# A change to a kernel

A Trainium2 kernel in raw Bass. Each change is traced through the code before it is run; then its result is given, and at the end why.

## The inputs

From the reference program:

~~~python
D_MODEL = 1024
BATCH = 1
SEQ = 512
DEPTH = 1
DEC_BATCH = 8
DEC_SEQ = 8
PAST_LEN = 2048
PAGE_SIZE = 128
N_HEADS = 8
HEAD_DIM = 128
HD_ATT = N_HEADS * HEAD_DIM
ATT_SCALE = HEAD_DIM ** -0.5
N_IDX_HEADS = 8
IDX_DIM = 64
IDX_SCALE = IDX_DIM ** -0.5 * N_IDX_HEADS ** -0.5
TOPK_MAX = 256
Q_BLOCK = 32
N_BUCKETS = 32
MAX_DISTANCE = 128
CHUNK = 128
SG_GROUPS = 8
SG_GROUP_DIM = 128
D_SG = SG_GROUPS * SG_GROUP_DIM
D_FF = 2816
CONV_W = 3
EPS = 1e-6
IN_SPLIT_SIZES = (HD_ATT, HD_ATT, HD_ATT, N_IDX_HEADS * IDX_DIM, N_IDX_HEADS, IDX_DIM, D_SG, D_SG, D_MODEL, D_MODEL)
W_IN_COLS = sum(IN_SPLIT_SIZES)
kernel_name = 'hybrid_dsa_gmlp_convffn_step'
_drawn_inputs = setup_inputs
def setup_inputs(seed: int = 0) -> dict:
    key = jax.random.key(seed)
    ks = jax.random.split(key, 24)
    f32 = jnp.float32
    n_pages = PAST_LEN // PAGE_SIZE
    n_used = DEC_BATCH * n_pages
    n_phys = n_used + n_used // 4
    def nrm(k, shape, scale=1.0):
        return jax.random.normal(k, shape, f32) * scale
    page_table = jax.random.permutation(ks[6], n_phys)[:n_used].reshape(DEC_BATCH, n_pages).astype(jnp.int32)
    return {
        'x_prompt': nrm(ks[0], (BATCH, SEQ, D_MODEL)),
        'x_sample': nrm(ks[1], (DEC_BATCH, DEC_SEQ, D_MODEL)),
        'cache_k': nrm(ks[2], (DEPTH, n_phys, PAGE_SIZE, N_HEADS, HEAD_DIM)),
        'cache_v': nrm(ks[3], (DEPTH, n_phys, PAGE_SIZE, N_HEADS, HEAD_DIM)),
        'cache_idx_k': nrm(ks[4], (DEPTH, n_phys, PAGE_SIZE, IDX_DIM)),
        'state_ffn_conv': nrm(ks[5], (DEPTH, DEC_BATCH, CONV_W - 1, 2 * D_FF)),
        'page_table': page_table,
        'rel_bias': nrm(ks[7], (N_BUCKETS, N_HEADS), 0.5),
        'norm_mix_g': 1.0 + nrm(ks[8], (DEPTH, D_MODEL), 0.05),
        'w_in': nrm(ks[9], (DEPTH, D_MODEL, W_IN_COLS), D_MODEL ** -0.5),
        'sg_norm_g': 1.0 + nrm(ks[10], (DEPTH, D_SG), 0.05),
        'sg_w_s': nrm(ks[11], (DEPTH, SG_GROUPS, CHUNK, CHUNK), CHUNK ** -0.5),
        'sg_b': 1.0 + nrm(ks[12], (DEPTH, SG_GROUPS, CHUNK), 0.05),
        'w_branch_a': nrm(ks[13], (DEPTH, HD_ATT, D_MODEL), HD_ATT ** -0.5),
        'w_branch_b': nrm(ks[14], (DEPTH, D_SG, D_MODEL), D_SG ** -0.5),
        'w_out': nrm(ks[15], (DEPTH, D_MODEL, D_MODEL), D_MODEL ** -0.5),
        'norm_ffn_g': 1.0 + nrm(ks[16], (DEPTH, D_MODEL), 0.05),
        'w_up': nrm(ks[17], (DEPTH, D_MODEL, 2 * D_FF), D_MODEL ** -0.5),
        'ffn_conv_w': nrm(ks[18], (DEPTH, CONV_W, 2 * D_FF), CONV_W ** -0.5),
        'ffn_conv_b': nrm(ks[19], (DEPTH, 2 * D_FF), 0.01),
        'w_down': nrm(ks[20], (DEPTH, D_FF, D_MODEL), D_FF ** -0.5),
        'norm_final_g': 1.0 + nrm(ks[21], (D_MODEL,), 0.05),
    }
def setup_inputs(seed=0):
    import zlib
    import numpy as np
    out = dict(_drawn_inputs(seed))
    spreads = {}
    factors = {'sg_b': 3.138, 'ffn_conv_b': 8.0}
    for name, (base, spread) in spreads.items():
        noise = np.random.default_rng([zlib.crc32(name.encode()), seed]).standard_normal(out[name].shape)
        drawn = base * np.exp(spread * noise) if base else spread * noise
        out[name] = jnp.asarray(drawn.astype(out[name].dtype))
    for name, factor in factors.items():
        out[name] = (out[name] * factor).astype(out[name].dtype)
    return out
~~~

## The kernel

This version passes the check below. Parts that the changes do not touch are left out, as marked.

~~~python
import math
from contextlib import ExitStack
import numpy as np
import concourse.bass as bass
from concourse import mybir
F32 = mybir.dt.float32
F32R = mybir.dt.float32r
I32 = mybir.dt.int32
ALU = mybir.AluOpType
ACT = mybir.ActivationFunctionType
AX_X = mybir.AxisListType.X
P = 128
D = 1024
KT = D // P
TP = 512
NB_, NS = 8, 8
TS = NB_ * NS
T = TP + TS
HALF = T // 2
R = 5
# ... lines 21 to 26 left out
NCOL = NPG * PAGE
HKEY = PAST // 2 + NS
FF = 2816
FB = FF // P
TOPK_P, TOPK_S = 128, 256
EPS = 1e-6
# ... lines 33 to 35 left out
MARK = -3.4028234663852886e38
# ... lines 37 to 89 left out
def hybrid_kernel(nc, x_prompt, x_sample, cache_k, cache_v, cache_idx_k, state_ffn_conv, page_table, rel_bias,
# ... lines 91 to 98 left out
    side_scr = {k: nc.dram_tensor(f"{k}_scratch", (P, KT, T), F32, kind="Internal").ap() for k in ('ga', 'gb', 'su')}
# ... lines 100 to 103 left out
        def add(self, *name):
            self.slots[name] = (self.fills, self.fills % self.banks, self.fills // self.banks)
            self.fills += 1
# ... lines 107 to 109 left out
        def add(self, *name, at=None):
            at = self.at if at is None else at
            self.slots[name] = (at, self.uses[at])
            self.uses[at] += 1
            self.at = 1 - at
    single, pair = Singles(4), Pairs()
# ... lines 116 to 135 left out
    for place in places:
        n = quota(place)
        whole = place[:3] if place[0] == 'K' else place
# ... lines 139 to 223 left out
    for a in range(2):
        single.add('rms', 1, a)
    for f in range(FB):
        pair.add('up', f, 0)
        pair.add('up', f, 1)
    for c in range(8):
# ... lines 230 to 240 stand in the diff
        n = len(chunk_list)
        slot_value[n % NW] += 16 * loads
# ... lines 243 to 250 left out
    for i in range(4):
        add_chunk(('v', i), 1, ('v', i, R - 1))
# ... lines 253 to 264 left out
    for c, kh in DOWN:
        add_chunk(('dn', c, kh), 1, ('dn', c))
    ctx = ExitStack()
    with ctx:
        def at(name, off, words, dt=F32, rows=P):
            return nc.alloc_sbuf_tensor_at(name, [rows, words], dt, offset=ARENA + 4 * off)
        def blocks(a, n):
            return a.rearrange("p (n c) -> p n c", n=n)
        BLK = KT * T
# ... lines 274 to 280 left out
        o_x = o_xl + BLK
        o_r1 = o_x + BLK
        o_r2 = o_r1 + 9728
        o_sr = o_r2 + 4608
        o_r3 = o_sr + NCOL
# ... lines 286 to 288 left out
        ST = at("ST", o_st, 120)
        VT = at("VT", o_vt, 200)
        ones = at("ones", o_ones, P)
# ... lines 292 to 294 left out
        W = [at(f"W{i}", o_w + 2048 * i, 2048) for i in range(NW)]
        WL = [at(f"WL{i}", o_w + 2048 * i, 2048, F32R) for i in range(NW)]
        WH = [at(f"WH{i}", o_wh + 2048 * i, 2048, F32R) for i in range(NH)]
        R1 = at("R1", o_r1, 9728)
        R2 = at("R2", o_r2, 4608)
        SR = at("SR", o_sr, NCOL)
        R3 = at("R3", o_r3, 7424)
        RB = at("RB", o_rb, 2048)
# ... lines 303 to 306 left out
        class Act:
            def __init__(self, name, hi, lo, n=KT):
                self.whole = blocks(at(name, lo, n * T)[:, :], n)
                self.hi = blocks(at(name + "_hi", hi, n * T, F32R)[:, :], n)
                self.lo = blocks(at(name + "_lo", lo, n * T, F32R)[:, :], n)
            def hi_block(self, k):
                return self.hi[:, k, :]
            def lo_block(self, k):
                return self.lo[:, k, :]
            def whole_block(self, k):
                return self.whole[:, k, :]
        xn1 = Act("xn1", o_xh, o_xl)
# ... lines 319 to 332 stand in the diff
        GA = [[at(f"G{i}{s}", o, 2 * T * n, d) for i, (o, n) in enumerate(((o_r1, NG), (o_xh, FB - NG)))]
              for s, d in (("", F32), ("_hilo", F32R))]
        o_conv = o_r1 + 2 * T * NG
        CV = at("CV", o_conv, 4752)
        RSF = at("RSF", o_conv + 4752, T)
        STH = at("STH", o_tmp, 1496)
        STG = at("STG", o_tmp, 2 * T)
        KNEW = blocks(STG[:, 128:640], H)
        stage = [STG[:, T * i:T * i + T] for i in range(2)]
        def gated(f, part):
            g, i = (0, f) if f < NG else (1, f - NG)
            return GA[1][g][:, 2 * T * i + T * part:2 * T * i + T * part + T]
# ... lines 345 to 350 left out
        ident = const('ident')
# ... lines 352 to 358 left out
        IKPAD = blocks(R2[:, 2880:3904], 2)
# ... lines 360 to 369 left out
        TMP32 = blocks(ST[:, 64:96], 4)
        IWC = ST[:, 96:100]
# ... lines 372 to 378 stand in the diff
        BT = blocks(RB[:, 0:2048], H)
        qT = blocks(R2[:, :], H)
        V = blocks(R1[:, 0:4096], 4)
        kT = blocks(R1[:, 4096:8704], H)
        Vn = R1[:, 8704:9728]
# ... lines 384 to 387 left out
        ring = [R1[:, 1024 * i:1024 * i + 1024] for i in range(8)]
        LS = blocks(R2[:, 0:2 * NCOL], 2)
        OS = [blocks(R2[:, 256 * i:256 * i + 256], 2) for i in range(2)]
        MG = SR
        QN = blocks(R1[:, 8192:8704], H)
        NBd = [R2[:, 4352:4608], at("NBd1", o_ikw, 256)[:, :]]
# ... lines 394 to 396 left out
        KH = [R1[:, 2048 * i:2048 * i + 2048] for i in range(4)]
        KTB = [blocks(a, 2) for a in (RB[:, 0:2048], R3[:, 0:2048], R3[:, 2048:4096])]
        SV = blocks(R1[:, 4608:9728], 5)
# ... lines 400 to 403 left out
        BD = blocks(R3[0:TS, 4096:4608], 8)
        TMPS = [SR[:, 576 * i:576 * i + 576] for i in range(2)]
# ... lines 406 to 417 stand in the diff
        RC = [ST[:, 36 + 16 * i:40 + 16 * i] for i in range(2)]
        SS = ST[:, 60:65]
# ... lines 420 to 422 left out
        def S_(name):
            if name not in sems:
                sems[name] = ctx.enter_context(nc.semaphore(name))
            return sems[name]
        single_filled = S_("single_filled")
# ... lines 428 to 435 left out
        def bank(*n):
            return PS[:, 4 + single.slots[n][1], :]
        def pbank(*n):
            return PS[:, 2 * pair.slots[n][0]:2 * pair.slots[n][0] + 2, :]
# ... lines 440 to 443 left out
        def filled(e, *n):
            if n in single.slots:
                e.wait_ge(single_filled, single.slots[n][0] + 1)
            else:
                at, use = pair.slots[n]
                e.wait_ge(pair_filled[at], use + 1)
        def drained(e, *n):
            if n in single.slots:
                e.wait_ge(single_drained[single.slots[n][1]], single.slots[n][2] + 1)
            else:
                at, use = pair.slots[n]
                e.wait_ge(pair_drained[at], use + 1)
        def claim(e, *n):
            if n in single.slots:
                _, k, use = single.slots[n]
                if use:
                    e.wait_ge(single_drained[k], use)
            else:
                k, use = pair.slots[n]
                if use:
                    e.wait_ge(pair_drained[k], use)
        def drains(*n):
            return single_drained[single.slots[n][1]] if n in single.slots else pair_drained[pair.slots[n][0]]
        def width(r):
            return P if r < 4 else TS
# ... lines 469 to 500 left out
        def split_low(e, *name):
            n, c = chunks[name][0], chunk_words(name)
            e.wait_ge(S_("high_ready"), n + 1)
            e.tensor_tensor(WL[n % NW][:, 0:c], W[n % NW][:, 0:c], WH[n % NH][:, 0:c].bitcast(F32),
                            ALU.subtract).then_inc(low_count[name][0], 1)
# ... lines 506 to 540 left out
        def load_keys(e, G, n):
            key_freed(e, G, n)
            kp, a = n // 2, n % 2
            e.indirect_dma_start(out=KH[(n + 2) % 4], out_offset=None,
# ... lines 545 to 550 stand in the diff
            def load_chunk(name):
                n = chunks[name][0]
                slot = n % NW
# ... lines 554 to 556 left out
                dst = blocks(W[slot][:, :], KT)
                if kind in ('iq', 'q', 'k', 'v', 'sv', 'su', 'gb', 'ga'):
                    c = COL[kind] + 256 * i
                    sp.dma_start(dst, w_in_v[:, :, c:c + 256]).then_inc(weights_in[slot], 16)
                elif kind == 'ikw':
                    d = W[slot][:, 0:576].rearrange("p (k c) -> p k c", k=KT)
# ... lines 563 to 573 left out
                else:
                    c, kh = name[1:]
# ... lines 576 to 579 left out
            for r in range(R):
                src = x_prompt[0, P * r:P * r + P, :] if r < 4 else x_sample.rearrange("b s d -> (b s) d")
                sp.dma_start(XL[0:width(r), r, :], src).then_inc(S_(f"x_in{r}"), 16)
# ... lines 583 to 598 left out
            for s in range(16):
# ... lines 600 to 604 left out
                if s == 7:
# ... lines 606 to 608 left out
                    sp.dma_start(x_scr[0], xT0).then_inc(S_("x_out"), 16)
# ... lines 610 to 660 left out
            sp.dma_start(SRAW[:, 0:5, :], raw[0:640, :].rearrange("(r p) c -> p r c", p=P)).then_inc(S_("state_in"), 16)
            sp.dma_start(SRAW[0:64, 5, :], raw[640:704, :]).then_inc(S_("state_in"), 16)
            for i in (2, 3):
                load_chunk(('out', i))
            for f in range(FB):
                load_chunk(('up', f))
                if f == 2:
                    drained(sp, 'out', 7)
                    drained(sp, 'out', 6)
                    sp.dma_start(x_scr[1], xT1).then_inc(S_("x_out"), 16)
            for c, kh in DOWN[:2]:
                load_chunk(('dn', c, kh))
            filled(sp, 'up', FB - 1, 1)
            sp.dma_start(xT2, x_scr[1]).then_inc(S_("x_back_ffn"), 16)
            for c, kh in DOWN[2:]:
                load_chunk(('dn', c, kh))
            sp.wait_ge(S_("conv_rows"), 1)
            filled(sp, 'ho', 1)
            drained(sp, 'ho', 1)
            sp.dma_start(conv_prompt[0].rearrange("o w (f c) -> (o w f) c", c=P), CO[0:88, 0, :])\
                .then_inc(S_("stored_sp"), 16)
# ... lines 682 to 692 stand in the diff
        def _(pool):
            steps = [0]
            def link(ins):
                steps[0] += 1
                ins.then_inc(S_("pool_step"), 1)
                pool.wait_ge(S_("pool_step"), steps[0])
# ... lines 699 to 701 left out
            pool.memset(ones[:, :], 1.0).then_inc(S_("ones_set"), 1)
# ... lines 703 to 738 left out
            pool.dma_start(ik_prompt[0, 0].rearrange("(r p) d -> p r d", p=P), IKWT[:, 0:4, 0:64])\
                .then_inc(S_("stored_pool"), 16)
            pool.dma_start(ik_sample[0].rearrange("b s d -> (b s) d"), IKWT[0:TS, 4, 0:64])\
                .then_inc(S_("stored_pool"), 16)
# ... lines 743 to 748 left out
            for r in range(R):
                drained(pool, 'kt', r, 1)
                drained(pool, 'kt', r, 0)
                dst = (k_prompt[0, 0, P * r:P * r + P].rearrange("p h d -> p (h d)") if r < 4
                       else k_sample[0].rearrange("b s h d -> (b s) (h d)"))
                pool.dma_start(dst, KO[r % 2][0:width(r), :]).then_inc(S_(f"k_stored{r % 2}"), 16)
# ... lines 755 to 793 left out
            pool.wait_ge(S_("stored_pool"), 32)
# ... lines 795 to 811 left out
            pool.dma_start(sgv_sample[0].rearrange("b s d -> (b s) d"), SV[0:TS, 4, :]).then_inc(S_("stored_pool"), 16)
            pool.wait_ge(S_("su_back"), 16)
            for g in range(8):
                drained(pool, 'sgs', g)
                pool.tensor_tensor(obT[:, g, :], obT[:, g, :], TMPS[g % 2], ALU.mult).then_inc(S_("ob_whole"), 1)
            for c in range(8):
                drained(pool, 'wb', c)
                pool.tensor_tensor(mT[:, c, :], mT[:, c, :], TMPS[c % 2], ALU.add)\
                    .then_inc(S_("merged"), 1)
# ... lines 821 to 827 stand in the diff
            filled(pool, 'rms', 1, 1)
            pool.wait_ge(S_("stored_pool"), 48)
            for i in range(2):
                for k in range(2):
                    link(pool.memset(HPb[i][k][:, 0:2], 0.0))
            drained(pool, 'state', 1)
            for f in range(FB):
                for k in range(2):
                    fb = FB * k + f
                    hp = HPb[f % 2][k]
                    smp = hp[:, 514:594].rearrange("p (b c) -> p b c", b=8)
                    if f >= 2:
                        pool.wait_ge(S_("act_whole"), f - 1)
# ... lines 841 to 843 left out
                for k in range(2):
                    fb = FB * k + f
                    hp = HPb[f % 2][k]
                    smp = hp[:, 514:594].rearrange("p (b c) -> p b c", b=8)
                    drained(pool, 'up', f, k)
# ... lines 849 to 851 left out
                last.then_inc(S_("conv_rows"), 1)
            squares_sum(2)
        @block.tensor
        def _(pe):
            def done(ins, *n):
                ins.then_inc(single_filled if n in single.slots else pair_filled[pair.slots[n][0]], 1)
            def split(name, width, nk=KT):
                n = chunks[name][0]
                pe.wait_ge(*low_count[name])
                return (blocks(WH[n % NH][:, 0:nk * width], nk), blocks(WL[n % NW][:, 0:nk * width], nk))
            def products(out, wts, cols, x, k, n, tokens, first, last):
                hi, lo = wts
# ... lines 864 to 873 stand in the diff
                        last = products(ptile(*name)[0:m, a, :], wts, cols, x, k, k,
                                        slice(HALF * a, HALF * a + HALF), k == 0, k == KT - 1)
                done(last, *name)
            def column(c):
# ... lines 878 to 886 stand in the diff
                    if k == 0:
                        claim(pe, 'rms', i, a)
                    last = pe.matmul(bank('rms', i, a)[:, 0:HALF], ones[:, :], SQ[i][:, k, HALF * a:HALF * a + HALF],
                                     start=(k == 0), stop=(k == KT - 1))
                    if k == KT - 1:
                        done(last, 'rms', i, a)
            def row_tile(kind, c, r, first=0, last=KT):
                hi, lo = split((kind, c), 256)
                if first == 0:
                    claim(pe, kind, c, r)
                out, t = pbank(kind, c, r)[0:width(r), 0, 0:256], slice(P * r, P * r + width(r))
                for k in range(first, last):
                    pe.matmul(out, xn1.hi_block(k)[:, t], hi[:, k, :], start=(k == 0), stop=False)
# ... lines 900 to 903 left out
            def column_tile(kind, c, first=0, last=2 * KT):
                wts = split((kind, c // 2), 256)
# ... lines 906 to 939 left out
            for m in range(4):
                project3(('iq', m), split(('iq', m // 2), 256), column(m), xn1,
                         (lambda k: pe.wait_ge(S_("xn_ready"), k + 1)) if m == 0 else None)
# ... lines 943 to 1032 left out
            for h in range(H + 1):
# ... lines 1034 to 1036 left out
                if h:
                    drained(pe, 'pt', h - 1, 3)
# ... lines 1039 to 1052 left out
            for G in range(2):
# ... lines 1054 to 1091 left out
                for b in range(4):
                    claim(pe, 'o', G, b)
                    for kp in range(NPG):
# ... lines 1095 to 1102 left out
                        for u in range(2):
                            for j in range(4):
                                h = 4 * u + j
                                last = pe.matmul(bank('o', G, b)[32 * j:32 * j + 32, HD * u:HD * u + HD],
                                                 PTs[:, u, kp, 32 * j:32 * j + 32], page[:, HD * h:HD * h + HD],
                                                 start=(kp == 0 and u == 0), stop=(kp == NPG - 1),
                                                 skip_group_check=True)
# ... lines 1110 to 1142 left out
            for c in range(8):
                project3(('wb', c), split(('wb', c // 2), 256), column(c), ob,
                         (lambda k: pe.wait_ge(S_("ob_split"), k + 1)) if c == 0 else None)
            for c in range(8):
                project3(('out', c), split(('out', c // 2), 256), column(c), mg,
                         (lambda k: pe.wait_ge(S_("mg_split"), k + 1)) if c == 0 else None)
                if c == 0:
                    pe.wait_ge(S_("state_in"), 32)
                    for q in range(2):
                        claim(pe, 'state', q)
                        for i in range(4 if q == 0 else 2):
                            n = 64 if (q, i) == (1, 1) else P
# ... lines 1155 to 1167 stand in the diff
                    claim(pe, 'dn', c)
                for a in range(2):
                    out, t = ptile('dn', c)[:, a, :], slice(HALF * a, HALF * a + HALF)
                    for k in range(11):
                        n = 11 * kh + k
# ... lines 1173 to 1175 left out
                        pe.matmul(out, hi[:, k, :], gated(n, 1)[:, t], start=False, stop=False)
                        last = pe.matmul(out, lo[:, k, :], gated(n, 0)[:, t], start=False, stop=(n == FB - 1))
                if kh == 0:
# ... lines 1179 to 1184 stand in the diff
                    pe.wait_ge(S_("conv_rows"), FB)
                    for q in range(2):
                        claim(pe, 'ho', q)
                        for i in range(4 if q == 0 else 3):
                            n = 4 * q + i
                            src = HCP if n == 0 else HCS[:, P * (n - 1):min(P * n, 704)]
# ... lines 1191 to 1206 stand in the diff
                n, value = chunks[name]
                act.wait_ge(weights_in[n % NW], value)
                if n >= NH:
                    chunk_used(act, n - NH)
# ... lines 1211 to 1219 stand in the diff
                act.activation(RS[i], RS[i], ACT.Sqrt).then_inc(S_("rms_root"), 1)
            def high(x, k, ready, value, signal):
                act.wait_ge(S_(ready), value)
                act.activation(x.hi_block(k), x.whole_block(k), ACT.Copy).then_inc(S_(signal), 1)
            after = split_after(split_high)
            def side_tile(*tile):
# ... lines 1226 to 1231 left out
                if kind == 'sv':
                    n = width(tile[2])
                    dst, src = stage[i % 2][0:n, 0:256], pbank(*tile)[0:n, 0, 0:256]
                    out = sv_scr[tile[2], 0:n, 256 * c:256 * c + 256]
                else:
                    dst, src, out = halves(stage[i % 2]), ptile(*tile), side_scr[kind][:, c, :]
# ... lines 1238 to 1240 left out
                act.dma_start(out, dst if kind == 'sv' else stage[i % 2]).then_inc(S_(f"side_stored{i % 2}"), 16)
# ... lines 1242 to 1244 left out
            def query(c):
                after('q', c)
                filled(act, 'q', c)
                act.activation(halves(qT[:, c, :]), ptile('q', c), ACT.Copy, scale=ATT_SCALE).then_inc(drains('q', c), 1)
            for r in range(R):
                filled(act, 'x', r, 0)
                act.activation(xT0[:, 0:4, P * r:P * r + width(r)], blocks(bank('x', r, 0), 4)[:, :, 0:width(r)],
                               ACT.Copy).then_inc(drains('x', r, 0), 1)
            drained(act, 'x', R - 1, 0)
# ... lines 1254 to 1257 left out
            for h in range(H):
                filled(act, 'bias', h)
                act.activation(BV[:, h, :], bank('bias', h)[:, 0:BIASW], ACT.Copy).then_inc(drains('bias', h), 1)
            for k in range(KT):
                high(xn1, k, "xn_whole", k + 1, "xn_high")
            for m in range(4):
                after('iq', m)
                filled(act, 'iq', m)
                act.activation(halves(iqT[:, m, :]), ptile('iq', m), ACT.Copy).then_inc(drains('iq', m), 1)
            after('ikw')
            filled(act, 'ikw')
            act.activation(halves(IKW[0:72, :]), ptile('ikw')[0:72], ACT.Copy).then_inc(drains('ikw'), 1)
# ... lines 1270 to 1278 left out
            for s in range(18):
                if s < 16:
# ... lines 1281 to 1283 left out
                    act.activation(IKT[s % 2], bank('t', s), ACT.Copy).then_inc(drains('t', s), 1)
# ... lines 1285 to 1298 left out
            for c in range(8):
                after('k', c)
                filled(act, 'k', c)
                act.activation(halves(kT[:, c, :]), ptile('k', c), ACT.Copy).then_inc(drains('k', c), 1)
            for r in range(R):
                for q in range(2):
# ... lines 1305 to 1307 left out
                    act.activation(KO[r % 2][0:width(r), 512 * q:512 * q + 512], bank('kt', r, q)[0:width(r)],
                                   ACT.Copy).then_inc(drains('kt', r, q), 1)
# ... lines 1310 to 1316 left out
            for c in range(4):
# ... lines 1318 to 1325 left out
                for r in range(R):
# ... lines 1327 to 1329 left out
                    dst = V[:, r, 256 * c:256 * c + 256] if r < 4 else Vn[0:TS, 256 * c:256 * c + 256]
                    act.activation(dst, pbank('v', c, r)[0:width(r), 0, 0:256], ACT.Copy).then_inc(drains('v', c, r), 1)
            for h in range(H + 1):
                if h:
# ... lines 1334 to 1336 left out
                    act.activation(oaT[:, h - 1, 0:TP], bank('pv', h - 1), ACT.Copy).then_inc(drains('pv', h - 1), 1)
                if h < H:
# ... lines 1339 to 1341 left out
                    for r in range(4):
                        filled(act, 'pt', h, r)
                        act.activation(PT[:, 0:r + 1, P * r:P * r + P], blocks(bank('pt', h, r), 4)[:, 0:r + 1, :],
                                       ACT.Copy).then_inc(drains('pt', h, r), 1)
# ... lines 1346 to 1387 left out
            for g in range(8):
                act.activation(oa.hi_block(g), oa.whole_block(g), ACT.Copy).then_inc(S_("oa_high"), 1)
# ... lines 1390 to 1392 left out
            for r in range(R):
                act.activation(SV[0:width(r), r, :], SV[0:width(r), r, :], ACT.Gelu_apprx_tanh)\
# ... lines 1395 to 1398 left out
            act.activation(SS, SS, ACT.Sqrt).then_inc(S_("sv_root"), 1)
            after('wa', 6)
# ... lines 1401 to 1431 stand in the diff
                    act.wait_ge(S_("state_put"), 2 * f + k + 1)
                    fb = FB * k + f
                    act.activation(CB[f % 2][k], hp[:, 2:594], ACT.Identity, bias=VT[:, 156 + fb:157 + fb],
                                   scale=VT[:, 112 + fb:113 + fb]).then_inc(S_("tap2_done"), 1)
                act.wait_ge(S_("taps_done"), 2 * f + 1)
                act.activation(CB[f % 2][0], CB[f % 2][0], ACT.Silu).then_inc(S_("silu_done"), 1)
            split_high('dn', *DOWN[1])
# ... lines 1439 to 1453 stand in the diff
            def link(ins):
                steps[0] += 1
                ins.then_inc(S_("dve_step"), 1)
                dve.wait_ge(S_("dve_step"), steps[0])
            def low(x, k, ready, value, signal):
                dve.wait_ge(S_(ready), value)
                dve.tensor_tensor(x.lo_block(k), x.whole_block(k), x.hi_block(k).bitcast(F32), ALU.subtract)\
                    .then_inc(S_(signal), 1)
            after = split_after(lambda *name: split_low(dve, *name) if name[0] not in POOL_SPLITS else None)
            def squares_low():
# ... lines 1464 to 1486 stand in the diff
                    .then_inc(drains('x', r, 1), 1)
            drained(dve, 'x', R - 1, 1)
            squares_low()
            filled(dve, 'vec')
            dve.tensor_copy(VT[:, :], bank('vec')[:, 0:200]).then_inc(drains('vec'), 1)
# ... lines 1492 to 1498 stand in the diff
            dve.wait_ge(S_("consts_in"), 16)
            dve.tensor_copy(MS[:, 0:P], const('caus'))
# ... lines 1501 to 1517 left out
            dve.tensor_tensor(TMP32, blocks(bank('iwrep')[:, 0:32], 4),
                              const('hmask')[:, None, :].broadcast_to([P, 4, 8]), ALU.mult).then_inc(drains('iwrep'), 1)
# ... lines 1520 to 1533 left out
            for r in range(1, 4):
                n, o = P * (r + 1), SP_OFF[r]
                for h in range(H):
# ... lines 1537 to 1540 left out
                    else:
                        dve.wait_ge(S_("relu_used"), k)
                        dve.scalar_tensor_tensor(MS[:, o:o + n], RL[k % 2][:, 0:n], IWS[:, r, h:h + 1],
                                                 MS[:, o:o + n], ALU.mult, ALU.add).then_inc(S_("relu_used"), 1)
# ... lines 1545 to 1550 left out
            for kc in range(4):
                filled(dve, 'ss', kc)
                rows, o = slice(TS * (kc // 2), TS * (kc // 2) + TS), 512 * (kc % 2)
                dve.tensor_copy(S[rows, o:o + 512], pbank('ss', kc)[rows, 0, :]).then_inc(drains('ss', kc), 1)
# ... lines 1555 to 1592 left out
            def prompt_max(h):
                for r in range(4):
# ... lines 1595 to 1597 left out
                    dve.tensor_tensor_reduce(out=L[h % 2][:, o:o + n], in0=bank('pl', h, r)[:, 0:n], in1=MB[:, o:o + n],
                                             scale=1.0, scalar=MARK, op0=ALU.add, op1=ALU.max,
                                             accum_out=MX[h % 2][:, r:r + 1]).then_inc(drains('pl', h, r), 1)
                drained(dve, 'pl', h, 3)
                dve.tensor_scalar(NM[h % 2], MX[h % 2], -1.0, None, ALU.mult).then_inc(S_("max_ready"), 1)
# ... lines 1603 to 1619 left out
            for G in range(2):
# ... lines 1621 to 1671 left out
                dve.tensor_scalar(NM[0][:, 0:2], MX[0][:, 0:2], -1.0, None, ALU.mult).then_inc(S_("sample_max"), 1)
# ... lines 1673 to 1694 left out
            for c in range(8):
# ... lines 1696 to 1705 left out
                if c == 5:
                    dve.tensor_scalar(SS, SS, 1.0 / D, EPS, ALU.mult, ALU.add).then_inc(S_("sv_mean"), 1)
# ... lines 1708 to 1720 left out
            dve.tensor_tensor(BD.rearrange("p g (b t) -> p g b t", b=8),
# ... lines 1722 to 1724 left out
                              .broadcast_to([TS, 8, 8, 8]), ALU.mult).then_inc(drains('bd'), 1)
# ... lines 1726 to 1740 left out
            for c in range(8):
# ... lines 1742 to 1747 left out
                dve.tensor_tensor(halves(TMPS[c % 2]), halves(GBT[:, c, :]), ptile('wb', c), ALU.mult)\
                    .then_inc(drains('wb', c), 1)
                if c:
                    low(mg, c - 1, "mg_high", c, "mg_split")
            low(mg, 7, "mg_high", 8, "mg_split")
# ... lines 1753 to 1755 left out
                dve.tensor_tensor(halves(x[:, c, :]), halves(x[:, c, :]), ptile(kind, c), ALU.add)\
                    .then_inc(drains(kind, c), 1)
# ... lines 1758 to 1776 stand in the diff
                    dve.wait_ge(S_("tap2_done"), 2 * f + k + 1)
                    link(dve.scalar_tensor_tensor(cb, hp[:, 1:593], VT[:, 68 + fb:69 + fb], cb, ALU.mult, ALU.add))
                    dve.scalar_tensor_tensor(cb, hp[:, 0:592], VT[:, 24 + fb:25 + fb], cb, ALU.mult, ALU.add)\
# ... lines 1780 to 1785 left out
                dve.tensor_tensor(a[:, 0:TP], cg[:, 0:TP], cv[:, 0:TP], ALU.mult)
                dve.tensor_tensor(blocks(a[:, TP:T], 8), window(cg), window(cv), ALU.mult).then_inc(S_("act_whole"), 1)
                if f:
                    gated_low(f - 1)
            split_low(dve, 'dn', *DOWN[1])
# ... lines 1791 to 1800 stand in the diff
                        if q == 0:
                            dve.tensor_copy(CO[0:88, 0, :], bank('ho', 0)[0:88, 0:128])
                            dve.tensor_copy(CO[:, 1:4, :], blocks(bank('ho', 0)[:, 128:512], 3)).then_inc(drains('ho', 0), 1)
# ... lines 1804 to 1814 stand in the diff
def by_rest(a):
    return a.rearrange("p (k r) -> p r k", r=4)
# ... lines 1817 to 1821 left out
_OUTS = [(1, TP, D), (NB_, NS, D), (1, 1, TP, H, HD), (1, 1, TP, H, HD), (1, 1, TP, IDX), (1, 1, 2, 2 * FF),
         (1, NB_, NS, H, HD), (1, NB_, NS, H, HD), (1, NB_, NS, IDX), (1, NB_, 2, 2 * FF), (1, NB_, NS, D)]
# ... lines 1824 to 1840 left out
~~~

## The check

Each version is built for the chip and then run in the instruction-level simulator with its race detector on. The run must end, and the outputs must be finite and agree with the reference within bounds. A version can fail by a data race, a semaphore race, a deadlock, NaN or inf, wrong values, a read of memory that it has not written, or a refusal by the build. The simulator fills memory that was never written with NaN and refuses most reads of bytes that still belong to an earlier tile. The race detector takes semaphore waits and drains, with what follows from them, as order. Queue order serves between TensorE's matmuls and transposes, except in the row-tile case below; on another engine it does not order a compute instruction's write after an earlier compute instruction's read, whatever the distance. It also counts as data races, when nothing orders them, two engines on one PSUM bank and 32-partition quadrant, reads included; two matmuls from different row tiles of one tiling mode into one bank and quadrant; and two Pool instructions in which different Q7 cores both read or both write the same 16 partitions, the cores being counted from each operand's start partition. A wait on an engine's compute instruction covers its earlier compute instructions. Most reads of SBUF or PSUM bytes last written under another tensor's name are refused, padding included.

## Change 1, to the kernel above

~~~diff
--- before.py
+++ after.py
@@ -230,11 +230,11 @@
         pair.add('dn', c)
     single.add('ho', 0)
     single.add('ho', 1)
-    for a in range(2):
-        single.add('rms', 2, a)
-    for q in range(2):
-        for r in range(R):
-            single.add('y', r, q)
+    for c in range(8):
+        if c == 7:
+            single.add('ms')
+        single.add('y', c, 0)
+        single.add('y', c, 1)
     NW, NH = 3, 2
     chunks, slot_value, chunk_list = {}, [0] * NW, []
     def add_chunk(name, loads, last_tile):
@@ -319,14 +319,13 @@
         xn2 = Act("xn2", o_xl, o_x)
         oa = Act("oa", o_r1, o_x)
         ob = Act("ob", o_r1, o_r2)
-        mg = Act("mg", o_x, o_r3 + 4608)
+        mg = Act("mg", o_r1 + 4608, o_r3 + 4608)
         GAT = blocks(at("GAT", o_xl, BLK)[:, :], KT)
         GBT = blocks(at("GBT", o_xh, BLK)[:, :], KT)
         xT0 = blocks(at("xT0", o_x, BLK)[:, :], KT)
         xT1 = blocks(at("xT1", o_xh, BLK)[:, :], KT)
         xT2 = blocks(at("xT2", o_xl, BLK)[:, :], KT)
         SQ = [blocks(at(f"SQ{i}", o, BLK)[:, :], KT) for i, o in enumerate((o_xh, o_r1, o_x))]
-        YN = SQ[2]
         xT = [xT0, xT1, xT2]
         oaT, obT, mT = oa.whole, ob.whole, mg.whole
         NG = 18
@@ -372,7 +371,7 @@
         MAX8P = ST[:, 100:108]
         M8 = ST[TS:P, 16:24]
         EDGE, ABOVE, EQUAL, ALLOWED, SECOND = (ST[:, i:i + 1] for i in range(5))
-        RS = [SR[:, 0:T], RSF[:, :], RSF[:, :]]
+        RS = [SR[:, 0:T], RSF[:, :]]
         S, S1 = SR[:, 0:HKEY], SR[:, NCOL - HKEY:NCOL]
         MASK = SR[:, 0:NCOL - 1024]
         BEST, OTHER = STG[:, 640:896], STG[:, 896:1152]
@@ -406,12 +405,13 @@
         JUNK = SR[:, 1152:2176]
         HPb = [[CV[:, 594 * (2 * i + k):594 * (2 * i + k) + 594] for k in range(2)] for i in range(2)]
         CB = [[CV[:, 2376 + 592 * (2 * i + k):2968 + 592 * (2 * i + k)] for k in range(2)] for i in range(2)]
-        SRAW = blocks(R1[:, 5760:6528], 6)
+        SRAW = blocks(R2[:, 0:768], 6)
         STT_ = STH[:, 0:704]
         HCP = STH[:, 704:792]
         HCS = STH[:, 792:1496]
-        CO = blocks(RB[:, 0:896], 7)
-        YO = blocks(R1[:, 0:1024 * R], R)
+        CO = blocks(SQ[2].rearrange("p k t -> p (k t)")[:, 3 * T:3 * T + 896], 7)
+        YG = [SQ[2].rearrange("p k t -> p (k t)")[:, 3 * T + 896 + T * i:3 * T + 896 + T * i + T] for i in range(2)]
+        YO = blocks(at("YO", o_conv, 1024 * R)[:, :], R)
         MX = [ST[:, 24 + 16 * i:28 + 16 * i] for i in range(2)]
         NM = [ST[:, 28 + 16 * i:32 + 16 * i] for i in range(2)]
         SU = [ST[:, 32 + 16 * i:36 + 16 * i] for i in range(2)]
@@ -545,6 +545,11 @@
                                  in_=cache_k[0].rearrange("n (k r) h d -> (n k) (r h d)", r=2),
                                  in_offset=bass.IndirectOffsetOnAxis(ap=KROW[:, 16 * G + kp:16 * G + kp + 1], axis=0),
                                  element_offset=2 * D * a).then_inc(key_in[n % 4], 16)
+        def at_square(i, k):
+            return 1 + k % 2 if i == 2 and k else k
+        def store_rows(e, r):
+            dst = y_prompt[0, P * r:P * r + P, :] if r < 4 else y_sample.rearrange("b s d -> (b s) d")
+            e.dma_start(dst, YO[0:width(r), r, :]).then_inc(S_("y_stored"), 16)
         @block.sync
         def _(sp):
             w_in_v = w_in[0].rearrange("(k p) n -> p k n", p=P)
@@ -682,11 +687,9 @@
             cs = conv_sample[0].rearrange("b w (f c) -> (b w f) c", c=P)
             sp.dma_start(cs[0:640, :].rearrange("(r p) c -> p r c", p=P), CO[:, 1:6, :]).then_inc(S_("stored_sp"), 16)
             sp.dma_start(cs[640:704, :], CO[0:64, 6, :]).then_inc(S_("stored_sp"), 16)
-            for r in range(R):
-                drained(sp, 'y', r, 0)
-                drained(sp, 'y', r, 1)
-                dst = y_prompt[0, P * r:P * r + P, :] if r < 4 else y_sample.rearrange("b s d -> (b s) d")
-                sp.dma_start(dst, YO[0:width(r), r, :]).then_inc(S_("y_stored"), 16)
+            for n, r in enumerate((0, 2, 4)):
+                sp.wait_ge(S_("rows_dve"), n + 1)
+                store_rows(sp, r)
             sp.wait_ge(S_("stored_sp"), 48)
             sp.wait_ge(S_("y_stored"), 16 * R)
         @block.gpsimd
@@ -821,7 +824,7 @@
             def squares_sum(i):
                 for k in range(1, 7):
                     pool.wait_ge(S_("squares_act"), (0, 4, 12)[i] + k + 1)
-                    pool.tensor_tensor(SQ[i][:, 0, :], SQ[i][:, 0, :], SQ[i][:, k, :], ALU.add)\
+                    pool.tensor_tensor(SQ[i][:, 0, :], SQ[i][:, 0, :], SQ[i][:, at_square(i, k), :], ALU.add)\
                         .then_inc(S_("squares_summed"), 1)
                     pool.wait_ge(S_("squares_summed"), 6 * i - 6 + k)
             squares_sum(1)
@@ -864,10 +867,12 @@
                 pe.matmul(out, hi[:, k, cols], x.hi_block(n)[:, tokens], start=first, stop=False)
                 pe.matmul(out, hi[:, k, cols], x.lo_block(n)[:, tokens], start=False, stop=False)
                 return pe.matmul(out, lo[:, k, cols], x.hi_block(n)[:, tokens], start=False, stop=last)
-            def project3(name, wts, cols, x, ready=None):
+            def project3(name, wts, cols, x, ready=None, between=None):
                 claim(pe, *name)
                 m = cols.stop - cols.start
                 for a in range(2):
+                    if between and a == 1:
+                        between()
                     for k in range(KT):
                         if ready and a == 0:
                             ready(k)
@@ -878,9 +883,9 @@
                 return slice(P * (c % 2), P * (c % 2) + P)
             def rms_sum(i, k):
                 if i and k == 0:
-                    pe.wait_ge(S_("squares_summed"), 6 * i)
+                    pe.wait_ge(S_("squares_summed"), 6)
                 elif i or k < 4:
-                    pe.wait_ge(S_("squares_act"), (0, 4, 12)[i] + k + 1)
+                    pe.wait_ge(S_("squares_act"), 4 * i + k + 1)
                 else:
                     pe.wait_ge(S_("squares_dve"), k - 3)
                 for a in range(2):
@@ -1155,13 +1160,17 @@
                             last = pe.transpose(bank('state', q)[:, P * i:P * i + n], SRAW[0:n, 4 * q + i, :],
                                                 ident[0:n, 0:n])
                         done(last, 'state', q)
-            rms_sum(1, 0)
-            rms_sum(1, 7)
+            def ffn_sums():
+                rms_sum(1, 0)
+                rms_sum(1, 7)
             for f in range(FB):
                 wts = split(('up', f), 256)
                 for k2 in range(2):
-                    project3(('up', f, k2), wts, column(k2), xn2,
-                             (lambda k: pe.wait_ge(S_("xn_ready"), 8 + k + 1)) if (f, k2) == (0, 0) else None)
+                    if (f, k2) == (0, 0):
+                        project3(('up', f, k2), wts, column(k2), xn2,
+                                 lambda k: pe.wait_ge(S_("ffn_ready"), k + 1), ffn_sums)
+                    else:
+                        project3(('up', f, k2), wts, column(k2), xn2)
             def down(c, kh):
                 hi, lo = split(('dn', c, kh), P, 11)
                 if kh == 0:
@@ -1179,6 +1188,19 @@
                     last.then_inc(S_("down_halves"), 1)
                 else:
                     done(last, 'dn', c)
+            def turn_rows(c):
+                pe.wait_ge(S_("gained"), c + 1)
+                claim(pe, 'y', c, 0)
+                for r in range(4):
+                    last = pe.transpose(bank('y', c, 0)[:, P * r:P * r + P], YG[c % 2][:, P * r:P * r + P], ident)
+                done(last, 'y', c, 0)
+                claim(pe, 'y', c, 1)
+                done(pe.transpose(bank('y', c, 1)[0:TS, 0:P], YG[c % 2][:, TP:T], ident), 'y', c, 1)
+            def token_sums(k):
+                for r in range(R):
+                    last = pe.matmul(bank('ms')[0:width(r), r:r + 1], SQ[2][:, at_square(2, k), P * r:P * r + width(r)], ones[:, 0:1],
+                                     start=(k == 0 and r == 0), stop=(k == 7), skip_group_check=True)
+                return last
             for c, kh in DOWN:
                 down(c, kh)
                 if (c, kh) == (1, 1):
@@ -1191,16 +1213,14 @@
                             m = src.shape[-1]
                             last = pe.transpose(bank('ho', q)[0:m, P * i:P * i + P], src, ident)
                         done(last, 'ho', q)
-            rms_sum(2, 0)
-            rms_sum(2, 7)
-            for q in range(2):
-                pe.wait_ge(S_("xn_whole"), 20 + 4 * q)
-                for r in range(R):
-                    claim(pe, 'y', r, q)
-                    for i in range(4):
-                        last = pe.transpose(bank('y', r, q)[0:width(r), P * i:P * i + P],
-                                            YN[:, 4 * q + i, P * r:P * r + width(r)], ident)
-                    done(last, 'y', r, q)
+                if c and kh:
+                    turn_rows(c - 1)
+            claim(pe, 'ms')
+            pe.wait_ge(S_("squares_summed"), 12)
+            token_sums(0)
+            pe.wait_ge(S_("squares_act"), 20)
+            done(token_sums(7), 'ms')
+            turn_rows(7)
         @block.scalar
         def _(act):
             def split_high(*name):
@@ -1211,9 +1231,15 @@
                 c = chunk_words(name)
                 act.activation(WH[n % NH][:, 0:c], W[n % NW][:, 0:c], ACT.Copy).then_inc(S_("high_ready"), 1)
             def square(i, kind, c):
+                if i == 2 and c >= 3:
+                    act.wait_ge(S_("squares_summed"), 6 + c - 2)
                 if kind:
                     drained(act, kind, c)
-                act.activation(SQ[i][:, c, :], xT[i][:, c, :], ACT.Square).then_inc(S_("squares_act"), 1)
+                act.activation(SQ[i][:, at_square(i, c), :], xT[i][:, c, :], ACT.Square).then_inc(S_("squares_act"), 1)
+            def gain_high(c):
+                drained(act, 'out', c)
+                act.activation(xn2.hi_block(c), xT1[:, c, :], ACT.Copy, scale=VT[:, 8 + c:9 + c])\
+                    .then_inc(S_("ffn_high"), 1)
             def root(i):
                 drained(act, 'rms', i, 0)
                 drained(act, 'rms', i, 1)
@@ -1401,31 +1427,22 @@
             filled(act, 'wa', 7)
             for g in range(8):
                 high(ob, g, "ob_whole", g + 1, "ob_high")
+            act.wait_ge(S_("stored_pool"), 48)
             for c in range(8):
                 after('wb', c)
                 high(mg, c, "merged", c + 1, "mg_high")
             for c in range(8):
                 after('out', c)
+                gain_high(c)
                 square(1, 'out', c)
             root(1)
-            for k in range(KT):
-                high(xn2, k, "xn_whole", 8 + k + 1, "xn_high")
             def gated_high(f):
                 act.wait_ge(S_("act_whole"), f + 1)
                 act.activation(gated(f, 0), gated_whole(f), ACT.Copy).then_inc(S_("act_high"), 1)
             for f in range(FB):
                 for k in range(2):
                     after('up', f, k)
-                    filled(act, 'up', f, k)
-                    if f >= 2:
-                        act.wait_ge(S_("act_whole"), f - 1)
-                        act.wait_ge(S_("conv_rows"), f - 1)
-                    hp, pt = HPb[f % 2][k], pbank('up', f, k)
-                    act.activation(hp[:, 2:2 + HALF], pt[:, 0, 0:HALF], ACT.Copy)
-                    act.activation(hp[:, 2 + HALF:514], pt[:, 1, 0:TP - HALF], ACT.Copy)
-                    act.activation(hp[:, 514:594].rearrange("p (b c) -> p b c", b=8)[:, :, 2:10],
-                                   pt[:, 1, TP - HALF:HALF].rearrange("p (b c) -> p b c", b=8), ACT.Copy)\
-                        .then_inc(drains('up', f, k), 1)
+                    hp = HPb[f % 2][k]
                     if k == 1 and f:
                         gated_high(f - 1)
                     drained(act, 'up', f, k)
@@ -1439,15 +1456,27 @@
             gated_high(FB - 1)
             for i in (2, 3):
                 split_high('dn', *DOWN[i])
+            def rows_out(c):
+                filled(act, 'y', c, 0)
+                act.activation(YO[:, 0:4, P * c:P * c + P], blocks(bank('y', c, 0), 4), ACT.Copy)\
+                    .then_inc(drains('y', c, 0), 1)
+            act.wait_ge(S_("conv_rows"), FB)
+            act.wait_ge(S_("act_whole"), FB)
             for c in range(8):
                 for i in down_splits(c):
                     split_high('dn', *DOWN[i])
                 square(2, 'dn', c)
-            root(2)
-            for r in range(R):
-                filled(act, 'y', r, 0)
-                act.activation(YO[0:width(r), r, 0:512], bank('y', r, 0)[0:width(r)], ACT.Copy)\
-                    .then_inc(drains('y', r, 0), 1)
+                if c:
+                    rows_out(c - 1)
+            act.wait_ge(S_("rows_mean"), 2)
+            act.activation(SS, SS, ACT.Sqrt).then_inc(S_("rows_root"), 1)
+            rows_out(7)
+            act.wait_ge(S_("rows_scale"), 1)
+            drained(act, 'y', 7, 0)
+            for n, r in enumerate((1, 3)):
+                act.activation(YO[:, r, :], YO[:, r, :], ACT.Copy, scale=SS[:, r:r + 1]).then_inc(S_("rows_act"), 1)
+                act.wait_ge(S_("rows_act"), n + 1)
+                store_rows(act, r)
         @block.vector
         def _(dve):
             steps = [0]
@@ -1464,23 +1493,21 @@
                 for k in range(4, 8):
                     dve.tensor_tensor(SQ[0][:, k, :], xT0[:, k, :], xT0[:, k, :], ALU.mult)\
                         .then_inc(S_("squares_dve"), 1)
-            def normalise(i, gcol):
+            def root_mean(i):
                 for a in range(2):
                     filled(dve, 'rms', i, a)
                     dve.tensor_scalar(halves(RS[i])[:, a, :], bank('rms', i, a)[:, 0:HALF], 1.0 / D, EPS,
                                       ALU.mult, ALU.add).then_inc(drains('rms', i, a), 1)
                 dve.wait_ge(S_("rms_root"), i + 1)
                 link(dve.reciprocal(RS[i], RS[i]))
-                def whole(k):
-                    dst = YN if i == 2 else (xn1, xn2)[i].whole
-                    dve.scalar_tensor_tensor(dst[:, k, :], xT[i][:, k, :], VT[:, gcol + k:gcol + k + 1], RS[i],
+            def normalise():
+                root_mean(0)
+                for k in range(KT):
+                    dve.scalar_tensor_tensor(xn1.whole[:, k, :], xT0[:, k, :], VT[:, k:k + 1], RS[0],
                                              ALU.mult, ALU.mult).then_inc(S_("xn_whole"), 1)
-                for k in range(KT):
-                    whole(k)
-                    if i < 2 and k:
-                        low((xn1, xn2)[i], k - 1, "xn_high", 8 * i + k, "xn_ready")
-                if i < 2:
-                    low((xn1, xn2)[i], KT - 1, "xn_high", 8 * i + KT, "xn_ready")
+                    if k:
+                        low(xn1, k - 1, "xn_high", k, "xn_ready")
+                low(xn1, KT - 1, "xn_high", KT, "xn_ready")
             for r in range(R):
                 filled(dve, 'x', r, 1)
                 dve.tensor_copy(xT0[:, 4:8, P * r:P * r + width(r)], blocks(bank('x', r, 1), 4)[:, :, 0:width(r)])\
@@ -1492,7 +1519,7 @@
             drained(dve, 'vec')
             drained(dve, 'x', R - 1, 0)
             split_low(dve, 'iq', 0)
-            normalise(0, 0)
+            normalise()
             for t in (('iq', 0), ('iq', 2)):
                 after(*t)
             dve.wait_ge(S_("ident_in"), 16)
@@ -1758,19 +1785,36 @@
             for c in range(8):
                 after('out', c)
                 residual('out', xT1, f"x_back{c // 2}", c)
+                dve.wait_ge(S_("ffn_high"), c + 1)
+                dve.scalar_tensor_tensor(xn2.lo_block(c), xT1[:, c, :], VT[:, 8 + c:9 + c],
+                                         xn2.hi_block(c).bitcast(F32), ALU.mult, ALU.subtract)\
+                    .then_inc(S_("ffn_ready"), 1)
                 if c == 0:
                     for q in range(2):
                         filled(dve, 'state', q)
                         n = 512 if q == 0 else 192
                         dve.tensor_copy(STT_[:, 512 * q:512 * q + n], bank('state', q)[:, 0:n])\
                             .then_inc(drains('state', q), 1)
-            normalise(1, 8)
+            root_mean(1)
+            def up_out(f, k):
+                filled(dve, 'up', f, k)
+                if f >= 2:
+                    dve.wait_ge(S_("act_whole"), f - 1)
+                    dve.wait_ge(S_("conv_rows"), f - 1)
+                hp, pt = HPb[f % 2][k], pbank('up', f, k)
+                dve.tensor_tensor(hp[:, 2:2 + HALF], pt[:, 0, 0:HALF], RSF[:, 0:HALF], ALU.mult)
+                dve.tensor_tensor(hp[:, 2 + HALF:514], pt[:, 1, 0:TP - HALF], RSF[:, HALF:TP], ALU.mult)
+                dve.tensor_tensor(hp[:, 514:594].rearrange("p (b c) -> p b c", b=8)[:, :, 2:10],
+                                  pt[:, 1, TP - HALF:HALF].rearrange("p (b c) -> p b c", b=8),
+                                  RSF[:, TP:T].rearrange("p (b c) -> p b c", b=8), ALU.mult)\
+                    .then_inc(drains('up', f, k), 1)
             def gated_low(f):
                 dve.wait_ge(S_("act_high"), f + 1)
                 dve.tensor_tensor(gated(f, 1), gated_whole(f), gated(f, 0).bitcast(F32), ALU.subtract)\
                     .then_inc(S_("act_ready"), 1)
             for f in range(FB):
                 for k in range(2):
+                    up_out(f, k)
                     after('up', f, k)
                     fb = FB * k + f
                     hp, cb = HPb[f % 2][k], CB[f % 2][k]
@@ -1791,10 +1835,22 @@
             gated_low(FB - 1)
             for i in (2, 3):
                 split_low(dve, 'dn', *DOWN[i])
+            def rows_last(c):
+                filled(dve, 'y', c, 1)
+                dve.tensor_copy(YO[0:TS, 4, P * c:P * c + P], bank('y', c, 1)[0:TS, 0:P]).then_inc(drains('y', c, 1), 1)
+            link(dve.memset(SS, 1.0))
+            dve.wait_ge(S_("conv_rows"), FB)
             for c in range(8):
                 for i in down_splits(c):
                     split_low(dve, 'dn', *DOWN[i])
                 residual('dn', xT2, "x_back_ffn", c)
+                if c >= 2:
+                    filled(dve, 'y', c - 2, 1)
+                drained(dve, 'dn', c)
+                dve.tensor_scalar(YG[c % 2], xT2[:, c, :], VT[:, 16 + c:17 + c], None, ALU.mult)\
+                    .then_inc(S_("gained"), 1)
+                if c:
+                    rows_last(c - 1)
                 if c == 1:
                     for q in range(2):
                         filled(dve, 'ho', q)
@@ -1804,11 +1860,20 @@
                         else:
                             dve.tensor_copy(CO[:, 4:6, :], blocks(bank('ho', 1)[:, 0:256], 2))
                             dve.tensor_copy(CO[0:64, 6, :], bank('ho', 1)[0:64, 256:384]).then_inc(drains('ho', 1), 1)
-            normalise(2, 16)
-            for r in range(R):
-                filled(dve, 'y', r, 1)
-                dve.tensor_copy(YO[0:width(r), r, 512:1024], bank('y', r, 1)[0:width(r)])\
-                    .then_inc(drains('y', r, 1), 1)
+            filled(dve, 'ms')
+            dve.tensor_scalar(SS[:, 0:4], bank('ms')[:, 0:4], 1.0 / D, EPS, ALU.mult, ALU.add).then_inc(S_("rows_mean"), 1)
+            dve.tensor_scalar(SS[0:TS, 4:5], bank('ms')[0:TS, 4:5], 1.0 / D, EPS, ALU.mult, ALU.add)\
+                .then_inc(S_("rows_mean"), 1)
+            dve.wait_ge(S_("rows_root"), 1)
+            dve.reciprocal(SS, SS).then_inc(S_("rows_scale"), 1)
+            dve.wait_ge(S_("rows_scale"), 1)
+            rows_last(7)
+            drained(dve, 'y', 7, 0)
+            drained(dve, 'y', 7, 1)
+            for r in (0, 2, 4):
+                w = width(r)
+                dve.tensor_scalar(YO[0:w, r, :], YO[0:w, r, :], SS[0:w, r:r + 1], None, ALU.mult)\
+                    .then_inc(S_("rows_dve"), 1)
 def backwards(a):
     n = a.shape[-1]
     return bass.AP(a.tensor, a.offset + n - 1, [a.ap[0], [-1, n]])
~~~

### Trace

1. Hunks in order.
- Singles: `rms 2` and the old `y r q` fills go; `y c 0`, `y c 1` for c 0..7 come, with `ms` before `y 7`.
- `mg.hi` moves from o_x to o_r1+4608; `YN` and the third `RS` go.
- `SRAW` moves to R2[0:768]; `CO` and the new `YG` take blocks 3 onward of SQ[2] (o_x); `YO` moves to o_conv.
- `at_square` and `store_rows` are new; sp stores rows 0, 2, 4.
- Pool's sum uses `at_square`.
- PE: `project3` gets `between`; `rms_sum` is renumbered; `ffn_sums`, `turn_rows` and `token_sums` come.
- ACT: `gain_high`, a `stored_pool` 48 wait, `rows_out`, final scaling of rows 1, 3; the up drain leaves ACT.
- DVE: xn2.lo is made directly, `up_out` drains up times RSF, then `YG`, `rows_last` and the final scale.

2. mg.hi spans R1 words 4608..9216, where SV (4608..9728) lived. Can a write hit a live SV? The store of SV row 4 is the third 16 on `stored_pool` after the 32, and ACT waits for 48. PE's sgs reads precede `drained(pool,'sgs',g)`, then `ob_whole`, then the wb products behind `merged`. Closed. SQ[1] covers o_r1 0..4608, so it does not meet mg.hi.

3. SRAW in R2[0:768] lies on ob.lo blocks 0 and 1, which PE reads through wb 7. Does the load wait for that? The lines before `sp.dma_start(SRAW[:, 0:5, :]...` are left out. The loads of xT1 (`x_back0..3`) overwrite GBT at o_xh, read by DVE up to wb 7, so the last must follow that drain. No such load appears on sp after SRAW in the printed lines, though the issuing queue is unseen. Not settled; no printed line shows a fault. The later side closes: the state transposes precede gated f=8, which reaches R2.

4. xn2 in the out loop, c=0: `residual` increments the out drain; ACT waits on it and writes hi at o_xl; DVE waits `ffn_high` 1 and writes lo at o_x from xT1 and hi. That wait also orders DVE's own residual write. Old tenants: GAT (o_xl) and oa.lo (o_x) are last read in wa, and mg.hi no longer sits at o_x. c=7 ends with `ffn_ready` 8. Can ACT and DVE block each other? ACT's split precedes its gain, and DVE's low split waits for that high split, not the reverse. No cycle.

5. PE up (0,0): half 0 waits `ffn_ready` 1..8, then `ffn_sums` waits `squares_summed` 6 and `squares_act` 4+7+1=12, which out 7's square gives. The rms fills use single banks and up a pair, so the running half's banks are untouched; the single order is unchanged. DVE's `root_mean(1)` fills RSF, ACT's `root(1)` follows, then the linked reciprocal. RSF shares bytes with mg.lo, but the out matmuls end before rms in program order.

6. `up_out` has one PSUM input and one SBUF input, legal for VectorE: PSUM halves 288 and 224+64 match RSF 0:288, 288:512, 512:576. The norm is per token, so multiplying after the projection is the same maths. At f=2 it waits `act_whole` 1 and `conv_rows` 1, releasing HPb[0]. ACT lost those two waits; does its CB write at f=2 still follow f=0's readers? It waits `drained(act,'up',f,k)`, incremented by DVE after those waits. Covered. f=21 likewise with 20. ACT's `gated_high(f-1)` needs only DVE's f-1, so DVE's `gated_low(f-1)` cannot deadlock.

7. `drained` counts: the third `tensor_tensor` carries the increment, and a wait on it covers the earlier two. DVE's tap reads wait `tap2_done`, which follows that drain, so the same-engine read is ordered.

8. YO at o_conv spans 5120 words over CV (4752) and 368 of RSF. ACT waits `conv_rows` 22 and `act_whole` 22 before its first write. DVE waits `conv_rows` 22; is its write to YO[.,4] ordered after its own CB and RSF reads? `rows_last(0)` waits `y 0 1`, filled by PE after `gained` 1, an increment on a later DVE instruction. Ordered.

9. Squares of x2: blocks for c=0..7 are 0,2,1,2,1,2,1,2. At c=3 ACT waits `squares_summed` 7, pool having added k=1 from block 2; c=7 waits 11, k=5. Pool adds k=1..6, reaching 12. `token_sums(0)` reads block 0 at 12; `token_sums(7)` reads block 2 at `squares_act` 20. These blocks end at word 1728; CO is 1728..2624, YG 2624..3776, within 4608. xn2.lo there is dead by `filled up 21 1`, since dn follows.

10. `ms`: only k=0, r=0 has start with 128 output partitions. Per the Trainium skill's PSUM page that clears the bank's bits over all written quadrants, so columns 1..4 overwrite at k=0, then all add at k=7. Column 4 covers partitions 0..63, and DVE reads exactly `[0:TS, 4:5]`. Its bank has no drain increment; does a later claim need one? `y 7 0` and `y 7 1` are the next two of four banks, so none does.

11. Fill order from ho 0 as b: ho b, b+1; y 0 at b+2, b+3; y 6 at b+14, b+15; ms b+16; y 7 b+17, b+18. PE issues ho at (1,1) before `turn_rows(0)`, then y through 6, ms, y 7. It matches `single_filled`. y 1 0 claims ho 0's bank, drained at DVE's c=1, needed by PE only after dn 2.

12. YG: c=0,1 free; c=2 waits `y 0 1`, c=7 waits `y 5 1`, both behind PE's transposes of that slot. `drained(dve,'dn',c)` orders residual before the gain. PE's `turn_rows(c-1)` needs `gained` c, from DVE's iteration c-1; DVE's iteration c needs `down(c,1)`, issued before it. No cycle. All 576 columns are written under SQ[2]'s name.

13. CO: four copies write every byte sp later stores (0:88 of row 0, rows 1..5, 0:64 of row 6), behind `drained(sp,'ho',1)`.

14. Finish: `SS` is memset whole, so partitions 64..127 of column 4 hold 1.0. `rows_mean` 2, ACT root, `rows_root`, reciprocal, `rows_scale` 1. ACT waits for that and its own `y 7 0` drain before rows 1, 3; DVE waits on both y 7 drains before 0, 2, 4. Stores follow `rows_act` or `rows_dve`. `y_stored` totals 5×16=80=16·R. The row-major result times 1/rms equals the old output.

15. `ACT.Copy` with a per-partition scale is a new form. The ScalarE pages give scale as an immediate or a [128,1] pointer and note only that Copy has its own operand handling, so a refusal is possible but not indicated.

16. The printed lines show every moved buffer released by a wait and every count reached. The riskiest new access is SRAW over ob.lo, whose ordering line is left out; the riskiest printed one is YO over CV and RSF, closed by the `act_whole` and `conv_rows` waits and the `gained` chain. A pass is forecast, with a race at SRAW as the main alternative.

Verdict before the run: it passes the check (chance of passing: 73 in 100).

### Result

The version passed the check.

## Why change 1 passed

A near version failed with a data race:

~~~text
RaceCondition: Single-core race (core 0)
WRITE(YO_104) without proper synchronization with prior op WRITE(RB_67) which is DVE instruction #1005, but this WRITE is only synchronized with DVE instructions through #1004.
Prior Instruction I-20634 : DVE TensorScalarPtr wait:S[pair_drained1]>=82 out=[dt.float32@RB_67_set+896:[[2048, 128], [1, 576]]] in=[dt.float32@xT2_91_set+1152:[[4608, 128], [1, 576]], dt.float32@VT_50_set+18:[[200, 128], [1, 1]]] op0=AluOpType.mult reverse0=False op1=AluOpType.bypass reverse1=False apply_transpose=False is_tensor_scalar_addr=False is_scalar_tensor_tensor=False is_tensor_tensor_scan=False negate_second_output=False  update:S[gained]++1
[cut]
~~~

From that version to this one:

~~~diff
--- before.py
+++ after.py
@@ -410,6 +410,6 @@
         HCP = STH[:, 704:792]
         HCS = STH[:, 792:1496]
-        CO = blocks(RB[:, 0:896], 7)
-        YG = [RB[:, 896 + T * i:896 + T * i + T] for i in range(2)]
+        CO = blocks(SQ[2].rearrange("p k t -> p (k t)")[:, 3 * T:3 * T + 896], 7)
+        YG = [SQ[2].rearrange("p k t -> p (k t)")[:, 3 * T + 896 + T * i:3 * T + 896 + T * i + T] for i in range(2)]
         YO = blocks(at("YO", o_conv, 1024 * R)[:, :], R)
         MX = [ST[:, 24 + 16 * i:28 + 16 * i] for i in range(2)]
@@ -546,4 +546,6 @@
                                  in_offset=bass.IndirectOffsetOnAxis(ap=KROW[:, 16 * G + kp:16 * G + kp + 1], axis=0),
                                  element_offset=2 * D * a).then_inc(key_in[n % 4], 16)
+        def at_square(i, k):
+            return 1 + k % 2 if i == 2 and k else k
         def store_rows(e, r):
             dst = y_prompt[0, P * r:P * r + P, :] if r < 4 else y_sample.rearrange("b s d -> (b s) d")
@@ -823,5 +825,5 @@
                 for k in range(1, 7):
                     pool.wait_ge(S_("squares_act"), (0, 4, 12)[i] + k + 1)
-                    pool.tensor_tensor(SQ[i][:, 0, :], SQ[i][:, 0, :], SQ[i][:, k, :], ALU.add)\
+                    pool.tensor_tensor(SQ[i][:, 0, :], SQ[i][:, 0, :], SQ[i][:, at_square(i, k), :], ALU.add)\
                         .then_inc(S_("squares_summed"), 1)
                     pool.wait_ge(S_("squares_summed"), 6 * i - 6 + k)
@@ -1197,5 +1199,5 @@
             def token_sums(k):
                 for r in range(R):
-                    last = pe.matmul(bank('ms')[0:width(r), r:r + 1], SQ[2][:, k, P * r:P * r + width(r)], ones[:, 0:1],
+                    last = pe.matmul(bank('ms')[0:width(r), r:r + 1], SQ[2][:, at_square(2, k), P * r:P * r + width(r)], ones[:, 0:1],
                                      start=(k == 0 and r == 0), stop=(k == 7), skip_group_check=True)
                 return last
@@ -1230,7 +1232,9 @@
                 act.activation(WH[n % NH][:, 0:c], W[n % NW][:, 0:c], ACT.Copy).then_inc(S_("high_ready"), 1)
             def square(i, kind, c):
+                if i == 2 and c >= 3:
+                    act.wait_ge(S_("squares_summed"), 6 + c - 2)
                 if kind:
                     drained(act, kind, c)
-                act.activation(SQ[i][:, c, :], xT[i][:, c, :], ACT.Square).then_inc(S_("squares_act"), 1)
+                act.activation(SQ[i][:, at_square(i, c), :], xT[i][:, c, :], ACT.Square).then_inc(S_("squares_act"), 1)
             def gain_high(c):
                 drained(act, 'out', c)
~~~

The easiest place to break is `YG`, which DVE rewrites for each `c` while transposed, still unscaled blocks already go into `YO`. In the near version `YG` was `RB[:, 896 + T * i:896 + T * i + T]`, and the message reports a `YO_104` write meeting DVE #1005, a write at `RB_67_set+896`. Input offset 1152 = 2·576 and VT column 18 = 16+2 make #1005 the gain of c=2. So `YO` at `o_conv` reaches into `RB`; the line for `o_rb` is left out, and the overlap is taken from the message.

The second writer is cut from the print. Likely it is in iteration c=2 (`rows_last(1)`): it follows `drained(..., 'dn', 2)`, the residual just before #1005, hence "only synchronized with DVE instructions through #1004".

The passing version puts `YG` in SQ[2], words 2624..3776 from `o_x`, below `o_r1 = o_x + BLK`; `YO` starts above `o_r1`. The two share no bytes. Room comes from `at_square`, which keeps the squares in blocks 0 to 2, and `act.wait_ge(S_("squares_summed"), 6 + c - 2)` holds a reused block until Pool has added it.

The deciding rule, that a write over bytes which DVE wrote earlier needs a wait or an explicit drain behind that write, comes from the message; the check's line on queue order names only a write after an earlier read. A chip run: not run.

The trace in hindsight. The forecast was right. Step 9 decided most: it recounted the blocks 0,2,1,2,1,2,1,2, the waits 7 and 11, and the words 1728, 2624 and 3776, all correct. Step 8 listed what `YO` covers as CV and 368 words of RSF, and no step set `YO` against `YG`, the pair that failed in the near version; the bounds in step 9 imply the answer without stating it. No step about the code is shown false, but step 16's "every moved buffer released by a wait" overstates the printed lines, since step 3 had left `SRAW` unsettled. Step 3 rested on left-out lines; the run shows no race at `SRAW` in the simulator. Step 15's doubt is settled for the build: `ACT.Copy` with a per-partition scale was accepted.

To carry over. When a small rotating buffer is moved in a change that also lays a large output buffer over an old arena, compare the two word ranges directly, and then recount the waits that guard whatever was folded to make room.
